# A change to a kernel

A Trainium2 kernel in raw Bass. Each change is traced through the code before it is run; then its result is given, and at the end why.

## The inputs

From the reference program:

~~~python
D_MODEL = 1024
BATCH = 1
SEQ = 256
DEPTH = 2
PLE_DIM = 256
SC_WIDTH = 512
SC_CONV = 3
GLA_HEADS = 4
GLA_DK = 64
GLA_DV = 128
GLA_GATE_RANK = 16
GLA_TAU = 16.0
GLA_CHUNK = 64
MLA_HEADS = 4
MLA_NOPE = 128
MLA_ROPE = 64
MLA_V = 128
MLA_Q_RANK = 256
MLA_KV_RANK = 128
ROPE_THETA = 10000.0
Q_BLOCK = 128
N_GROUPS = 8
EXPERTS_PER_GROUP = 8
N_EXPERTS = N_GROUPS * EXPERTS_PER_GROUP
TOP_K = 2
EXPERT_HIDDEN = 256
MOE_BLOCK = 128
DN_ALPHA = (2 * DEPTH) ** 0.25
DN_BETA = (8 * DEPTH) ** -0.25
LN_EPS = 1e-5
RMS_EPS = 1e-6
GLA_QK = GLA_HEADS * GLA_DK
GLA_VW = GLA_HEADS * GLA_DV
MLA_QK = MLA_NOPE + MLA_ROPE
MLA_VW = MLA_HEADS * MLA_V
IN_SPLIT_SIZES = (SC_WIDTH, SC_WIDTH, SC_WIDTH,
                  GLA_QK, GLA_QK, GLA_VW, GLA_GATE_RANK, GLA_VW,
                  MLA_Q_RANK, MLA_KV_RANK, MLA_ROPE,
                  D_MODEL, D_MODEL, D_MODEL)
BR_WIDTH = SC_WIDTH + GLA_VW + MLA_VW
kernel_name = "hybrid_conv_gla_mla_hmoe_deepnorm"
~~~

The reference program's inputs, by name, type and shape:

~~~text
x: float32 [1, 256, 1024]
p: float32 [2, 1, 256, 256]
positions: int32 [1, 256]
ln0_g: float32 [1024]
ln0_b: float32 [1024]
w_in: float32 [2, 1024, 6608]
w_conv: float32 [2, 3, 512]
w_gla_gate: float32 [2, 16, 256]
b_gla_gate: float32 [2, 256]
gla_norm_g: float32 [2, 128]
mla_q_norm_g: float32 [2, 256]
mla_kv_norm_g: float32 [2, 128]
w_uq: float32 [2, 256, 768]
w_ukv: float32 [2, 128, 1024]
w_br: float32 [2, 1536, 1024]
w_o: float32 [2, 1024, 1024]
ln1_g: float32 [2, 1024]
ln1_b: float32 [2, 1024]
w_grp: float32 [2, 1024, 8]
b_grp: float32 [2, 8]
w_exp: float32 [2, 1024, 8, 8]
b_exp: float32 [2, 8, 8]
w_gate: float32 [2, 64, 1024, 256]
w_up: float32 [2, 64, 1024, 256]
w_down: float32 [2, 64, 256, 1024]
ln2_g: float32 [2, 1024]
ln2_b: float32 [2, 1024]
w_ple_gate: float32 [2, 1024, 1024]
b_ple_gate: float32 [2, 1024]
w_ple_up: float32 [2, 256, 1024]
ln3_g: float32 [2, 1024]
ln3_b: float32 [2, 1024]
~~~

## The kernel

This version passes the check below. Parts that the changes do not touch are left out, as marked.

~~~python
from contextlib import ExitStack
import numpy as np
import concourse.bass as bass
from concourse import mybir
F32 = mybir.dt.float32
I32 = mybir.dt.int32
U32 = mybir.dt.uint32
ALU = mybir.AluOpType
ACT = mybir.ActivationFunctionType
AX = mybir.AxisListType
D, SEQ, DEPTH, PLE = 1024, 256, 2, 256
T, K = SEQ // 128, D // 128
# ... lines 13 to 16 left out
NG, EPG, NE, HID = 8, 8, 64, 256
# ... lines 18 to 29 left out
RING = 12
SLOT = 2048
GROUPS = NE // 4
# ... lines 33 to 40 left out
BRANCHES = ("a", "c", "b")
# ... lines 42 to 50 left out
assert len(JOBS) % 4 == 0
JOBS_OF = [len([j for j in JOBS[p::4] if j != "none"]) for p in range(4)]
UNITS = ["lat0", "lat1", "gr0", "gr1", "gqk0", "gqk1", "gv0", "gv1", "uq", "ukv", "ab0", "ab1", "ac0", "ac1",
# ... lines 54 to 57 left out
MOE0 = len(UNITS)
MOE_UNITS = ALLG * 12
TAIL = ["p", "pup", "pgw00", "pgw01", "pgw10", "pgw11", "bple", "ln2", "ln3"]
TAIL0 = MOE0 + MOE_UNITS
PER_LAYER = TAIL0 + len(TAIL)
OVERG = OVER // 4
MID = GROUPS // 2
LAST_DOWN = range(MOE0 + 12 * (ALLG - 1) + 8, MOE0 + 12 * ALLG)
SIG, MERGED, EARLY, LATE, XSLOT = RING + 1, RING, RING + 2, RING + 8, RING + 9
# ... lines 67 to 98 stand in the diff
        for q, slot in enumerate(slots):
            prev.append(last.get(slot))
            last[slot] = 1 + L * PER_LAYER + q
            table = over_landings if MOE0 + 12 * MID <= q < MOE0 + 12 * (MID + OVERG) else landings
            s, n = divmod(q - MOE0, 12)
            if 0 <= s < ALLG:
                n0, n1 = next(run for run in runs[s % 2] if run[0] <= n < run[1])
                leader = slots[q - n + n0]
                if n == n0 or loaded_singly(s, n):
                    table[leader] = table.get(leader, 0) + 1
                land.append(landings.get(leader, 0))
                over.append(over_landings.get(leader, 0))
                if n == n1 - 1:
                    land[q - n + n0], over[q - n + n0] = land[q], over[q]
            else:
                landings[slot] = landings.get(slot, 0) + 1
# ... lines 115 to 121 stand in the diff
SMALL_LOADS = 17
IDLE = {"first LayerNorm": 2, "first x": 1, "first xT": 0, "router": 0, "second LayerNorm": 6, "last hidden": 4, "last weights": 1, "last down": 1}
ROUND_LINKS, OVER_LINKS, TABLE_LINKS = 0, 0, 15
PAIRS = (MID - 2) // 2
def build(nc, a):
    ctx = ExitStack()
    with ctx:
        def sb(name, shape, dt=F32):
# ... lines 130 to 137 stand in the diff
        smask = sb("smask", [128, 128])
        tri = sb("tri", [128, 128])
        ones = sb("ones", [128, 128])
        iota = sb("iota", [128, NE])
        iota32m = sb("iota32m", [128, 7])
        cos = sb("cos", [128, T, ROPE // 2])
        sin = sb("sin", [128, T, ROPE // 2])
        pads = sb("pads", [128, 2560])
        qpad = pads[:, 0:1024].rearrange("p (h n) -> p h n", h=GH)
        ATm = pads[:, 1024:2048].rearrange("p (b n) -> p b n", b=T * GH)
        krp = pads[:, 2048:2560].rearrange("p (t i n) -> p t i n", t=T, i=2)
        mats = sb("mats", [128, 1288])
        wlr = mats[:, 0:128].rearrange("p (k n) -> p k n", k=K)
        gnorm = mats[:, 128:256]
        wr = mats[:, 256:832].rearrange("p (k n) -> p k n", k=K)
# ... lines 153 to 155 left out
        vecT = sb("vecT", [128, 65])
        lnT = sb("lnT", [128, 16])
        st = sb("st", [128, 64])
        minus_half = sb("minus_half", [128, 8])
        st6 = sb("st6", [128, T, 2, 6])
        mv = sb("mv", [128, T, 2])
        rstd = sb("rstd", [128, T])
        NS = 19592
        S = sb("scratch", [128, NS])
        used = [0]
        def area(n):
            o = used[0]
            used[0] += n
            assert used[0] <= NS, used[0]
# ... lines 170 to 218 left out
        slot0 = NS - 9 * SLOT
# ... lines 220 to 229 left out
        ln0rows = S[0:16, oK:oK + 128]
# ... lines 231 to 234 left out
        ws = {b: v2(oM if b == "a" else oKr, SLOT) for b in BRANCHES}
        xs_rv = [v2(oQ + 512 * i, 4, 128) for i in range(4)]
        xs_cx = [v2(o, 4, 128) for o in (oM + 2048, oM + 2560, oM + 3072, oAc)]
        t1_rv, t1_cx = v2(oYa, SLOT), v2(oM, SLOT)
# ... lines 239 to 243 left out
        assert oSt >= slot0 + 3 * SLOT and oSt + 3584 <= slot0 + 5 * SLOT
        glrT = za[:, 0, :]
        router_sums = v2(oAc, 2 * NLG)
        wr_bias = v2(oAc + 2 * NLG, K, NLG)
        x1T_of = [xT[:, :, 0:128], pads[:, 0:1024].rearrange("p (k n) -> p k n", k=K)]
        gmask_f = qk[:, 0, 0:128]
        used[0] = 0
        Pw = [v2(area(256), T, 128) for _ in range(2)]
        NR = 4 * (ALLG + 1)
        rankx = v2(area(T * NR), T, NR)
        wx = v2(area(T * NR), T, NR)
        by_group = v2(0, T, NE)
        nov = v2(area(NE), NE)
        cum = v2(area(NE), NE)
        ov = v2(area(4 * OVER), 4, OVER)
        cnt = v2(area(NE), NE)
        assert used[0] <= slot0
        xgT = pads[:, 0:1024].rearrange("p (k n) -> p k n", k=K)
# ... lines 262 to 268 stand in the diff
        rt = pads[:, 1168:1296].rearrange("p (t n) -> p t n", t=T)
        asg = pads[:, 1296:1424].rearrange("p (t n) -> p t n", t=T)
        alpha_ident = pads[:, 1424:1552]
        big = [pads[:, 1024 * i:1024 * i + 1024].rearrange("p (a b) -> p a b", a=OVER) for i in range(2)]
        oe = sb("oe", [128, OVER + 1], I32)
        idx = sb("idx", [128, 4, 8], U32)
        used[0] = slot0 + 2 * SLOT
# ... lines 276 to 278 left out
        ps = ctx.enter_context(nc.psum_tensor("ps", [128, 8, 512], F32))
        full = [sem(f"job_full{p}") for p in range(4)]
        free = [sem(f"job_free{p}") for p in range(4)]
        leaders = {layer["slots"][MOE0 + 12 * s + n0] for layer in PLAN for s in range(2) for n0, n1 in layer["runs"][s]}
        landed = {i: sem(f"landed{i}") for i in range(SLOTS) if i < RING or i in leaders}
        over_landed = {i: sem(f"over_landed{i}") for i in sorted(leaders)}
        ring_free = sem("ring_free")
# ... lines 286 to 318 left out
        h_full, silu_ready, h_ready = sem("h_full"), sem("silu_ready"), sem("h_ready")
        ht_full, ht_ready = sem("ht_full"), sem("ht_ready")
        y_low, y_full, y_ready, y_high = sem("y_low_full"), sem("y_full"), sem("y_ready"), sem("y_high")
# ... lines 322 to 341 left out
        def pair(name):
            p = job(name)[0]
            return ps[:, 2 * p:2 * p + 2, :].rearrange("p a b -> p (a b)")
        def half(name, i):
            return ps[:, 2 * job(name)[0] + i, :]
# ... lines 347 to 357 left out
            p, i = job(name)
            eng.wait_ge(free[p], L * JOBS_OF[p] + (i + 2))
        def unit_pos(name):
            return UNITS.index(name) if name in UNITS else TAIL0 + TAIL.index(name)
        def slot_ap(i):
# ... lines 363 to 379 stand in the diff
            return PLAN[L]["slots"][MOE0 + 12 * s + run_of(L, s, n)[0]]
        def unit(name, L):
            return slot_ap(PLAN[L]["slots"][unit_pos(name)])
        def wait_unit(eng, name, L):
            q = unit_pos(name)
            eng.wait_ge(landed[PLAN[L]["slots"][q]], 16 * PLAN[L]["land"][q])
        def wait_ln3(eng, L):
            if L:
                wait_unit(eng, "ln3", L - 1)
            else:
                eng.wait_ge(landed[PLAN[0]["carried"]], 16)
# ... lines 391 to 395 left out
        def alone(eng):
            eng.sem_inc(passed, 1)
# ... lines 398 to 406 left out
        def power(L, what, t=0):
# ... lines 408 to 411 left out
        def _(sp):
            def issue(q, L, src, dst):
                wait_slot(q, L)
                sp.dma_start(dst, src).then_inc(landed[PLAN[L]["slots"][q]], 16)
            def wait_slot(q, L):
                slot, prev = PLAN[L]["slots"][q], PLAN[L]["prev"][q]
                if prev is not None:
                    sp.wait_ge(ring_free, prev + 1)
                elif slot == XSLOT:
                    once(sp, "xp_ready", L)
                    once(sp, "acc_begun", L)
                elif slot == SIG:
                    sp.wait_ge(sig_used, 6 * L + 6)
                elif slot == MERGED:
                    wait_full(sp, "mT1_hi", L)
                elif slot in (EARLY + 1, EARLY + 2):
                    sp.wait_ge(sig_used, 6 * L + 6)
                elif slot == EARLY + 5:
                    wait_full(sp, "ybT", L)
                elif slot >= RING:
                    reader = unit_pos("wbr_b1" if slot == LATE else f"gate_{BRANCHES[-1]}01")
                    sp.wait_ge(ring_free, 1 + L * PER_LAYER + reader + 1)
            def w_rows(w, L, r0, nk, c0, nc_):
                return w[L:L + 1, r0:r0 + 128 * nk, c0:c0 + nc_].rearrange("l (k p) n -> p (l k) n", p=128)
            def rows_unit(q, L, w, r0, nk, c0, nc_):
                dst = slot_ap(PLAN[L]["slots"][q])[:, 0:nk * nc_].rearrange("p (k n) -> p k n", k=nk)
                issue(q, L, w_rows(w, L, r0, nk, c0, nc_), dst)
            def small_loads(L):
# ... lines 440 to 446 left out
                sp.dma_start(gnorm[:, :], a["gla_norm_g"][L:L + 1, :].to_broadcast([128, DV])).then_inc(small, 16)
# ... lines 448 to 453 left out
                sp.dma_start(br[:, 0:NG], a["b_grp"][L:L + 1, :].to_broadcast([128, NG])).then_inc(small, 16)
                sp.dma_start(br[:, NG:NLG], a["b_exp"][L:L + 1, :].to_broadcast([128, NE])).then_inc(small, 16)
# ... lines 456 to 460 left out
            for L in range(DEPTH):
                for q, name in enumerate(UNITS):
                    if q == 4:
                        if L == 0:
                            sp.dma_start(slot_ap(PLAN[0]["carried"]), a["ln0"].rearrange("g d -> (g d)").unsqueeze(0)
                                         .to_broadcast([128, 2 * D])).then_inc(landed[PLAN[0]["carried"]], 16)
# ... lines 467 to 475 left out
                    elif name.startswith("gate_"):
                        c0 = C_GATE + D * BROW[name[5]] + 512 * int(name[6])
                        rows_unit(q, L, a["w_in"], 512 * int(name[7]), 4, c0, 512)
                    elif name.startswith("wbr_"):
                        rows_unit(q, L, a["w_br"], 512 * BROW[name[4]], 4, 512 * int(name[5]), 512)
                    elif name.startswith("wo_"):
                        rows_unit(q, L, a["w_o"], 512 * int(name[4]), 4, 512 * int(name[3]), 512)
                    elif name == "ln1":
# ... lines 484 to 499 stand in the diff
                        experts = [L * NE + 4 * m + j for j in range(4)]
                    else:
# ... lines 502 to 511 stand in the diff
                        for n0, n1 in [run for run in PLAN[L]["runs"][m % 2] if run[0] < 4]:
                            q = MOE0 + 12 * m + n0
                            if h == 0:
                                sp.wait_ge(half_gate, L + 1)
                            else:
                                sp.wait_ge(ring_free, max(PLAN[L]["prev"][q:q + n1 - n0]) + 1)
                            alone(sp)
                            src = a["w_gate"][experts + n0:experts + n1, :, :].rearrange("e (p k) n -> p e (k n)", k=K)
                            c = slice(1024 * h, 1024 * h + 1024)
                            sp.dma_start(run_ap(PLAN[L]["slots"][q:q + n1 - n0])[:, :, c], src[:, :, c]).then_inc(
                                early_gate if h == 0 else landed[leader_of(L, m, n0)], 16)
                GATE, UP, GATE_UP, DOWN_LO, DOWN_HI = range(4), range(4, 8), range(8), range(8, 10), range(10, 12)
                def load_pairs(m, first=0):
                    with sp.Fori(first, PAIRS) as g:
                        for uu in range(2):
                            load_part(m + uu, GATE_UP, g)
                            load_part(m + uu - 1, DOWN_HI, g)
                            load_part(m + uu, DOWN_LO, g)
# ... lines 530 to 541 left out
                alone(sp)
                n_over = sp.value_load(oe[0:1, OVER:OVER + 1], min_val=0, max_val=OVER)
                with sp.If(n_over > 0):
                    load_part(MID - 1, DOWN_HI)
                    once(sp, "table_ready", L)
                    alone(sp)
                    with sp.Fori(0, OVERG // 2) as g:
                        for uu in range(2):
# ... lines 550 to 556 stand in the diff
                    load_part(MID - 1, DOWN_HI)
                    sp.sem_inc(ring_free, 12 * OVERG)
                    for q in range(MOE0 + 12 * MID, MOE0 + 12 * (MID + OVERG)):
                        sp.sem_inc(over_landed[leader_of(L, *divmod(q - MOE0, 12))], 16)
                load_part(MID, DOWN_LO)
                load_pairs(MID + 1)
# ... lines 563 to 565 left out
                for c, o, size in ((0, 0, D), (1, 0, 512), (1, 512, 512)):
                    for n in range(4):
                        if c == 0:
                            wait_slot(LAST_DOWN[n], L)
                        slot, e = PLAN[L]["slots"][LAST_DOWN[n]], L * NE + 4 * (GROUPS - 1) + n
                        src = a["w_down"][e:e + 1, :, :].rearrange("e (p c) n -> p c (e n)", c=2)
                        sp.dma_start(slot_ap(slot)[:, D * c + o:D * c + o + size], src[:, c, o:o + size]).then_inc(
                            landed[leader_of(L, ALLG - 1, 8 + n)] if c == 0 else (last_quarter if o else last_parts), 16)
                for i, name in enumerate(TAIL):
                    q = TAIL0 + i
                    if name in ("ln2", "ln3"):
                        issue(q, L, a[name][L:L + 1, :, :].rearrange("l g d -> l (g d)")
                              .to_broadcast([128, 2 * D]), slot_ap(PLAN[L]["slots"][q]))
                    elif name == "p":
                        rows_unit(q, L, a["p"], 0, T, 0, PLE)
                    elif name == "pup":
                        rows_unit(q, L, a["w_ple_up"], 0, 2, 0, D)
                    elif name.startswith("pgw"):
                        rows_unit(q, L, a["w_ple_gate"], 512 * int(name[4]), 4, 512 * int(name[3]), 512)
                    elif name == "bple":
                        issue(q, L, a["b_ple_gate"][L:L + 1, :].to_broadcast([128, D]),
                              slot_ap(PLAN[L]["slots"][q])[:, 0:D])
# ... lines 588 to 594 left out
        def _(pool):
# ... lines 596 to 603 left out
            pool.memset(ident[:, :], 0.0).then_inc(pool_chain, 1)
# ... lines 605 to 637 left out
            for L in range(DEPTH):
# ... lines 639 to 642 left out
                for i in range(3):
                    for t in range(T):
                        rsqrt_of_norm(L, f"ln{i + 1}", t, 6 * L + 2 * i + t + 3)
                    if i == 1 and L + 1 < DEPTH:
                        for t in range(T):
                            wait_full(pool, f"acc{t}", L)
                        pool.memset(pads[:, :], 0.0).then_inc(pads_zero, 1)
        @block.tensor
        def _(pe):
            mm = pe.matmul
# ... lines 653 to 696 left out
            def flush(ins):
                if pending[0]:
                    ins.then_inc(ring_free, pending[0])
                    pending[0] = 0
            def product(out, lhsT, rhs, more=False, signal=None):
                last = lhsT.shape[1] - 1
                for k in range(last + 1):
                    ins = mm(out, lhsT[:, k, :], rhs[:, k, :], start=(k == 0 and not more), stop=(k == last),
                             skip_group_check=True)
# ... lines 706 to 752 left out
            pe.transpose(ps[:, 6, 0:16], ln0rows, ident[0:16, 0:16]).then_inc(ln0_full, 1)
# ... lines 754 to 757 left out
            for L in range(DEPTH):
# ... lines 759 to 986 left out
                def gate(n, b):
# ... lines 988 to 1189 left out
                pe.sem_inc(ring_free, pending[0])
                pending[0] = 0
                r, counts = half("rank", 0)[:, 0:NE], half("rank", 1)[:, 256:256 + NE]
                mm(r, ones[:, :], asg[:, 0, :], start=True, stop=False, skip_group_check=True)
                once(pe, "asg_ready", L)
                mm(r, tri[:, :], asg[:, 1, :], start=False, stop=True, skip_group_check=True).then_inc(second_rank, 1)
                mm(counts, ones[:, :], asg[:, 0, :], start=True, stop=False, skip_group_check=True)
                end_job("rank", mm(counts, ones[:, :], asg[:, 1, :], start=False, stop=True, skip_group_check=True))
                begin_acc(1, 1).then_inc(ev["acc_begun"], 1)
                def slot_of(s, n, arrived, count, step):
                    q = MOE0 + 12 * s + n
                    n0, n1 = run_of(L, s, n)
                    if n == n0:
                        turn = 16 * PLAN[L][count][q]
                        each = 16 * (n1 - n0 if count == "over" else 1) * (1 if n < 10 else 2)
                        pe.wait_ge(arrived[leader_of(L, s, n)], turn if isinstance(step, int) else step * each + turn)
                    return slot_ap(PLAN[L]["slots"][q])
                def gather(c, pb):
                    pe.wait_ge(P_ready, c)
                    for k in range(K):
                        for t in range(T):
                            ins = mm(ps[:, k // 4, (k % 4) * 128:(k % 4) * 128 + 128], xT[:, k, 128 * t:128 * t + 128],
                                     Psel[pb][:, t, :], start=(t == 0), stop=(t == T - 1))
# ... lines 1213 to 1217 left out
                    pe.wait_ge(xg_d, c)
                def gate_up(s, arrived, count, step=0, first=False, between=None, taken=None):
                    for i in range(2):
                        w = [slot_of(s, 4 * i + j, arrived, count, step).rearrange("p (k n) -> p k n", k=K)
                             for j in range(4)]
                        for k in range(K):
# ... lines 1224 to 1236 stand in the diff
                            ins.then_inc(ring_free, 4)
# ... lines 1238 to 1246 stand in the diff
                    ins.then_inc(ht_full, 1)
                def weight_transposes(c, pb):
# ... lines 1249 to 1255 stand in the diff
                        slots = [PLAN[L]["slots"][q] for q in LAST_DOWN]
# ... lines 1257 to 1264 stand in the diff
                                if n0 == run_of(L, s, n0)[0]:
                                    pe.wait_ge(landed[leader_of(L, s, n0)], 16 * PLAN[L]["land"][q])
# ... lines 1267 to 1273 stand in the diff
                                ins.then_inc(ring_free, 3)
                        if cc == 1:
                            ins.then_inc((y_low, y_full)[n], 1)
                def combination(t, n):
                    return mm(half(f"acc{t}", n), PwT[:, 128 * t:128 * t + 128], ysb[:, n * 512:n * 512 + 512],
                              start=False, stop=True, skip_group_check=True)
                def combine(c, alone_behind=False):
                    pe.wait_ge(y_ready, c)
                    pe.wait_ge(pwt_ready, c)
                    for t in range(T):
                        for n in range(2):
                            if t == 0 and n == 1:
# ... lines 1286 to 1292 stand in the diff
                    pe.wait_ge(pwt_ready, c)
                    combination(0, 0).then_inc(ring_free, 1)
                    combination(1, 0).then_inc(low_combined, 1)
                    p_transposes()
                    pe.wait_ge(y_high, c)
                    end_job("acc0", combination(0, 1))
                    end_job("acc1", combination(1, 1))
                def p_transposes():
# ... lines 1301 to 1303 left out
                    for i in range(2):
                        for t in range(T):
                            o = i * SEQ + t * 128
                            ins = pe.transpose(pair("pTr")[:, o:o + 128], pin[:, t, i * 128:i * 128 + 128], ident[:, :])
                    end_job("pTr", ins)
                def section(s0, ends):
                    c0 = L * ALLG + s0
                    first = s0 == 0
                    def turn(uu, c, step, last=False):
                        gather(c + 2, (uu + 1) % 2)
                        hidden_transposes(c + 1)
                        gather_taken(c + 2)
                        if uu == 1:
                            pe.wait_ge(early_gate, 16 * sum(run[0] < 4 for layer in PLAN[:L + 1] for run in layer["runs"][0]))
                        weight_transposes(c + 1, uu % 2)
                        down(s0 + uu, landed, "land", step)
                        if last:
                            def between():
                                combine(c + 1)
                            gate_up(s0 + uu + 1, landed, "land", step, between=between)
                        else:
                            gate_up(s0 + uu + 1, landed, "land", step)
# ... lines 1326 to 1330 left out
                        gather(c0 + 1, 0)
                    gate_up(s0, landed, "land", first=True, taken=c0 + 1)
                    with pe.Fori(0, PAIRS) as g:
                        for uu in range(2):
                            turn(uu, g * 2 + (c0 + uu), g)
# ... lines 1336 to 1342 stand in the diff
                    down(s0 + MID - 1, landed, "land", parted=ends)
                    if ends:
                        last_combine(c0 + MID)
                    else:
                        combine(c0 + MID, True)
                section(0, False)
                once(pe, "over_ready", L)
                alone(pe)
                n_over = pe.value_load(oe[0:1, OVER:OVER + 1], min_val=0, max_val=OVER)
                with pe.If(n_over > 0):
                    with pe.Fori(0, OVERG // 2) as g:
                        for uu in range(2):
                            c = g * 2 + (L * ALLG + MID + uu + 1)
                            gather(c, 0)
                            gather_taken(c)
                            gate_up(MID + uu, over_landed, "over", g, first=True)
                            hidden_transposes(c)
                            weight_transposes(c, 0)
                            down(MID + uu, over_landed, "over", g)
                            combine(c, True)
                with pe.Else():
                    pe.drain()
                    for sm in (gathered_low, gathered, pwt_full, h_full, ht_full, y_low, y_full, combined):
                        pe.sem_inc(sm, OVERG)
                section(MID + OVERG, True)
                def ple_up(n, t):
# ... lines 1369 to 1371 left out
                    for k in range(2):
                        ins = mm(half(f"pu{n}", t), pT[:, k, 128 * t:128 * t + 128],
# ... lines 1374 to 1409 left out
        def _(act):
# ... lines 1411 to 1444 left out
            for L in range(DEPTH):
# ... lines 1446 to 1519 left out
                act.mul(alpha_ident, ident[:, :], ALPHA).then_inc(ev["alpha_ready"], 1)
# ... lines 1521 to 1536 left out
                act.copy(pair("logit0"), unit("ln1", L)[:, 0:D]).then_inc(gain_ready, 1)
# ... lines 1538 to 1557 left out
                def take_gather(c):
                    act.wait_ge(gathered_low, c)
                    act.copy(xgT[:, 0:4, :].rearrange("p k n -> p (k n)"), ps[:, 0, :]).then_inc(xg_a, 1)
                def take_silu(c):
                    act.wait_ge(h_full, c)
                    act.activation(silu, ps[:, 2, 0:256], ACT.Silu).then_inc(silu_ready, 1)
                def take_hidden(c):
                    act.wait_ge(ht_full, c)
                    act.copy(hT.rearrange("p c n -> p (c n)"), ps[:, 3, 0:256]).then_inc(ht_ready, 1)
                def take_down(c):
                    act.wait_ge(y_low, c)
                    act.copy(ysb[:, 0:512], ps[:, 0, :]).then_inc(y_ready, 1)
# ... lines 1570 to 1601 left out
                for t in range(T):
                    for n in range(2):
# ... lines 1604 to 1613 left out
                        if (t, n) == (0, 1) and L + 1 == DEPTH:
                            wait_unit(act, "ln3", L)
                            act.copy(pair("pg00"), unit("ln3", L)[:, 0:D]).then_inc(last_gain, 1)
        @block.vector
        def _(dve):
# ... lines 1619 to 1660 left out
            dve.tensor_copy(lnT[:, :], ps[:, 6, 0:16]).then_inc(lnT_ready, 1)
# ... lines 1662 to 1689 left out
            for L in range(DEPTH):
# ... lines 1691 to 1772 left out
                last = bcum.rearrange("p i (c n) -> p i c n", c=4)[:, :, :, 63]
# ... lines 1774 to 1846 left out
                def mask_and_max(t, name, sct, n):
                    wait_full(dve, name, L)
                    p2 = 2 * job(name)[0]
                    src = ps[:, p2:p2 + 2, 0:2 * n].rearrange("p b (h n) -> p b h n", h=2)
                    dst = sct.rearrange("p (b h) n -> p b h n", b=2)
# ... lines 1852 to 2001 left out
                def branch_out(n, b):
                    g, last = 3 * L + n, n == len(BRANCHES) - 1
                    pa, pb = half(f"br_{b}0", 0), half(f"br_{b}0", 1)
                    pc, pd = half(f"br_{b}1", 0), half(f"br_{b}1", 1)
                    def arrived(i):
# ... lines 2007 to 2067 left out
                for n, b in enumerate(BRANCHES):
                    pa, pb = half(f"gate_{b}P", 0), half(f"gate_{b}P", 1)
# ... lines 2070 to 2185 left out
                def rank(t):
# ... lines 2187 to 2197 left out
                    link(dve.tensor_scalar(rankx[:, t, 0:NE], rankx[:, t, 0:NE], 1.0, None, ALU.subtract))
                def one_hot(t, col, pb):
                    o = Psel[pb][:, t, :].rearrange("p (j r) -> p j r", j=4)
                    iota_b = iota[:, 0:32].unsqueeze(1).to_broadcast([128, 4, 32])
                    return dve.tensor_tensor(o, rankx[:, t, col].unsqueeze(2).to_broadcast([128, 4, 32]), iota_b,
# ... lines 2203 to 2212 left out
                one_hot(0, slice(0, 4), 0).then_inc(first_P, 1)
# ... lines 2214 to 2221 left out
                one_hot(1, slice(0, 4), 0).then_inc(P_ready, 1)
                wait_full(dve, "rank", L)
                done("rank", dve.tensor_copy(cnt, half("rank", 1)[:, 256:256 + NE]))
                dve.memset(rankx[:, :, NE + OVER:NR], -1.0)
                dve.memset(wx[:, :, NE + OVER:NR], 0.0)
                wait_read(dve, "rank", L)
                dve.wait_ge(P_ready, L * ALLG + 1)
                def build_P(col, pb, n):
                    for t in range(T):
                        ins = one_hot(t, col, pb)
                    ins.then_inc(P_ready, 1)
                    dve.wait_ge(P_ready, n)
                def weigh_P(col, pb):
                    for t in range(T):
                        ins = dve.tensor_tensor(Pw[pb][:, t, :].rearrange("p (j r) -> p j r", j=4),
                                                Psel[pb][:, t, :].rearrange("p (j r) -> p j r", j=4),
                                                wx[:, t, col].unsqueeze(2).to_broadcast([128, 4, 32]), ALU.mult)
                    ins.then_inc(weights_ready, 1)
                once(dve, "etop_ready", L)
                once(dve, "gexp_ready", L)
                link(dve.scalar_tensor_tensor(rt[:, :, 23:24], rt[:, :, 19:20], 1.0, rt[:, :, 17:18], ALU.add, ALU.mult))
                link(dve.reciprocal(rt[:, :, 23:24], rt[:, :, 23:24]))
                link(dve.tensor_tensor(rt[:, :, 24:25], rt[:, :, 23:24], rt[:, :, 19:20], ALU.mult))
                for t in range(T):
                    dve.tensor_scalar(wx[:, t, 0:NE], iota[:, :], rt[:, t, 25:26], rt[:, t, 23:24], ALU.is_equal, ALU.mult)
                    ins = dve.tensor_scalar(PwT[:, 64 * t:64 * t + 64], iota[:, :], rt[:, t, 26:27], rt[:, t, 24:25],
                                            ALU.is_equal, ALU.mult)
                link(ins)
                link(dve.tensor_tensor(wx[:, :, 0:NE], wx[:, :, 0:NE], PwT[:, 0:128].rearrange("p (t e) -> p t e", t=2), ALU.add))
                weigh_P(slice(0, 4), 0)
                def table():
                    i16 = iota[:, 0:OVER].unsqueeze(2).to_broadcast([128, OVER, NE])
                    def over_e(ap):
                        return ap.unsqueeze(1).to_broadcast([128, OVER, NE])
                    link(dve.tensor_tensor_scan(cum, ones[:, 0:NE], nov, 0.0, ALU.mult, ALU.add))
# ... lines 2257 to 2262 left out
                    signal("table_ready", dve.tensor_scalar(oe[:, 0:OVER], ov[:, 0, :], float(NE - 1), None, ALU.min))
                    link(dve.tensor_tensor(big[0], over_e(iota[:, :]),
                                           ov[:, 0, :].unsqueeze(2).to_broadcast([128, OVER, NE]), ALU.is_equal))
                    for t in range(T):
                        link(dve.tensor_tensor(big[1], big[0], over_e(rankx[:, t, 0:NE]), ALU.mult))
                        link(dve.tensor_reduce(rankx[:, t, NE:NE + OVER], big[1], AX.X, ALU.add))
                        dve.tensor_tensor(rankx[:, t, NE:NE + OVER], rankx[:, t, NE:NE + OVER], ov[:, 2, :],
                                          ALU.subtract)
                        link(dve.tensor_tensor(big[1], big[0], over_e(wx[:, t, 0:NE]), ALU.mult))
                        link(dve.tensor_reduce(wx[:, t, NE:NE + OVER], big[1], AX.X, ALU.add))
# ... lines 2273 to 2282 stand in the diff
                def take_down(c):
                    dve.wait_ge(y_full, c)
                    dve.tensor_copy(ysb[:, 512:1024], ps[:, 1, :]).then_inc(y_high, 1)
                def count_overfull():
                    link(dve.tensor_scalar(nov, cnt, 32.0, None, ALU.is_gt))
                    for m in range(2, 8):
# ... lines 2289 to 2291 left out
                def section(s0, m0):
                    c0 = L * ALLG + s0
                    take_gather(c0 + 1)
                    build_P(slice(4 * m0 + 4, 4 * m0 + 8), 1, c0 + 2)
                    weigh_P(slice(4 * m0 + 4, 4 * m0 + 8), 1)
# ... lines 2297 to 2299 left out
                    alone(dve)
                    with dve.Fori(0, PAIRS) as g:
                        ch.base, ch.c = g * ROUND_LINKS + begun, 0
                        for uu in range(ROUND):
                            c = g * ROUND + (c0 + uu + 1)
                            take_hidden(c)
# ... lines 2306 to 2308 left out
                            build_P(bass.ds(g * (4 * ROUND) + 4 * (m0 + uu + 2), 4), uu, c + 2)
                            weigh_P(bass.ds(g * (4 * ROUND) + 4 * (m0 + uu + 2), 4), uu)
                        assert ch.c == ROUND_LINKS
                    ch.base, ch.c = begun + PAIRS * ROUND_LINKS, 0
                    take_hidden(c0 + MID - 1)
# ... lines 2314 to 2320 stand in the diff
                start = ch.base + ch.c
                n_over = dve.value_load(oe[0:1, OVER:OVER + 1], min_val=0, max_val=OVER)
                with dve.If(n_over > 0):
                    ch.base, ch.c = start, 0
                    dve.wait_ge(combined, L * (ALLG - 1) + MID)
                    table()
                    alone(dve)
                    assert ch.c == TABLE_LINKS
                    with dve.Fori(0, OVERG) as g:
                        ch.base, ch.c = g * OVER_LINKS + (start + TABLE_LINKS), 0
                        c = g + (L * ALLG + MID + 1)
                        build_P(bass.ds(g * 4 + NE, 4), 0, c)
                        weigh_P(bass.ds(g * 4 + NE, 4), 0)
                        take_gather(c)
                        take_hidden(c)
                        take_PwT(c)
                        take_down(c)
                        assert ch.c == OVER_LINKS
                with dve.Else():
                    dve.drain()
                    for sm, n in ((P_ready, 1), (weights_ready, 1), (xg_d, 1), (pwt_ready, 1), (y_high, 1), (h_ready, 1)):
# ... lines 2342 to 2345 left out
                build_P(slice(4 * MID, 4 * MID + 4), 0, L * ALLG + MID + OVERG + 1)
                weigh_P(slice(4 * MID, 4 * MID + 4), 0)
# ... lines 2348 to 2409 left out
                last = L + 1 == DEPTH
# ... lines 2411 to 2454 left out
~~~

## The check

Each version is built for the chip and then run in the instruction-level simulator with its race detector on. The run must end, and the outputs must be finite and agree with the reference within bounds. A version can fail by a data race, a semaphore race, a deadlock, NaN or inf, wrong values, a read of memory that it has not written, or a refusal by the build. The simulator fills memory that was never written with NaN and refuses most reads of bytes that still belong to an earlier tile.

## Change 1, to the kernel above

~~~diff
--- before.py
+++ after.py
@@ -67,32 +67,37 @@
 SLOTS = RING + 10
 def split_runs(slots):
     runs, n = [], 0
-    for end in (4, 8, 10, 12):
+    for end in (4, 8):
         while n < end:
             m, step = n + 1, None
-            while m < end and XSLOT not in (slots[m - 1], slots[m]) and (slots[m] < RING) == (slots[n] < RING):
+            while m < end and (slots[m] < RING) == (slots[n] < RING):
                 d = slots[m] - slots[m - 1]
                 if d <= 0 or step not in (None, d):
                     break
                 step, m = d, m + 1
             runs.append((n, m))
             n = m
+    for n in (8, 10):
+        assert slots[n + 1] - slots[n] == 1 or (slots[n], slots[n + 1]) == (RING - 1, XSLOT)
+        runs.append((n, n + 2))
     return runs
+def place_of(j):
+    return 2 * (j % 2) + j // 2
 def loaded_singly(s, n):
     return s == 0 or (s == 1 and n < 10) or MID <= s < MID + OVERG or (s == ALLG - 1 and n >= 8)
 def plan():
-    order, last, landings, over_landings, layers = list(range(RING)), {}, {}, {}, []
+    order, last, landings, over_landings, layers = [(i - MOE0) % RING for i in range(RING)], {}, {}, {}, []
     last[order[-1]], landings[order[-1]] = 0, 1
     for L in range(DEPTH):
         r = [order[(MOE0 + i) % RING] for i in range(RING)]
-        gate = [[EARLY + 5, r[0], r[1], r[2]], [EARLY + 1, EARLY + 2, MERGED, SIG]]
+        gate = [[LATE, r[0], r[1], r[2]], [EARLY + 1, EARLY + 2, MERGED, SIG]]
         up = [[r[3], r[4], EARLY, EARLY + 3], r[7:11]]
-        down = [[r[5], r[6], EARLY + 4, LATE], [r[11], XSLOT, EARLY + 4, LATE]]
+        down = [[r[5], r[6], EARLY + 4, EARLY + 5], [r[11], XSLOT, EARLY + 4, EARLY + 5]]
         runs = [split_runs(gate[i] + up[i] + down[i]) for i in range(2)]
         slots = [order[q % RING] for q in range(MOE0)]
         for s in range(ALLG):
             slots += gate[s % 2] + up[s % 2] + down[s % 2]
-        slots += [r[0], r[1], r[2], r[3], r[4], r[5], r[7], r[8], r[9]]
+        slots += r[0:9]
         prev, land, over = [], [], []
         for i in range(RING, SLOTS):
             last[i] = None
@@ -115,7 +120,7 @@
                 land.append(landings[slot])
                 over.append(0)
         carried = order[-1]
-        order = [r[10], r[11], r[6], r[0], r[1], r[2], r[3], r[4], r[5], r[7], r[8], r[9]]
+        order = r[9:12] + r[0:9]
         layers.append(dict(slots=slots, prev=prev, land=land, over=over, carried=carried, runs=runs))
     return layers
 PLAN = plan()
@@ -130,8 +135,9 @@
             return ctx.enter_context(nc.sbuf_tensor(name, shape, dt))
         def sem(name):
             return ctx.enter_context(nc.semaphore(name))
-        ring = sb("ring", [128, RING, SLOT])
-        x = sb("x", [128, T, D])
+        ring_x = sb("ring_x", [128, RING + 1, SLOT])
+        ring = ring_x[:, 0:RING, :]
+        x = ring_x[:, RING, :].rearrange("p (t d) -> p t d", t=T)
         xT = sb("xT", [128, K, SEQ])
         ident = sb("ident", [128, 128])
         gmask = sb("gmask", [128, 128], I32)
@@ -262,7 +268,9 @@
         ysb = mats[:, 0:1024]
         silu = pads[:, 1024:1280]
         hperm = pads[:, 1280:1536].rearrange("p (c n) -> p c n", c=2)
+        hquarter = pads[:, 1280:1536].rearrange("p (c n) -> p c n", c=4)
         hT = pads[:, 1536:1792].rearrange("p (c n) -> p c n", c=2)
+        hT_pair = pads[:, 1536:1792].rearrange("p (c n) -> p c n", c=4)
         PwT = pads[:, 1792:2048]
         Psel = [pads[:, 2048 + 256 * i:2304 + 256 * i].rearrange("p (t n) -> p t n", t=T) for i in range(2)]
         lg = pads[:, 1024:1168].rearrange("p (t n) -> p t n", t=T)
@@ -363,17 +371,20 @@
             if i < RING:
                 return ring[:, i, :]
             if i == XSLOT:
-                return x.rearrange("p t d -> p (t d)")
+                return ring_x[:, RING, :]
             o = slot0 + SLOT * (i - RING)
             return S[:, o:o + SLOT]
         def run_ap(slots):
             step = slots[1] - slots[0] if len(slots) > 1 else 1
             if slots[0] < RING:
                 return ring[:, slots[0]:slots[-1] + 1:step, :]
-            if slots[0] == XSLOT:
-                return slot_ap(XSLOT).unsqueeze(1)
             o = RING
             return v2(slot0, 9, SLOT)[:, slots[0] - o:slots[-1] - o + 1:step, :]
+        def double_ap(L, s, n):
+            i = PLAN[L]["slots"][MOE0 + 12 * s + n]
+            if i < RING:
+                return ring_x[:, i:i + 2, :].rearrange("p a n -> p (a n)")
+            return S[:, slot0 + SLOT * (i - RING):slot0 + SLOT * (i - RING + 2)]
         def run_of(L, s, n):
             return next(run for run in PLAN[L]["runs"][s % 2] if run[0] <= n < run[1])
         def leader_of(L, s, n):
@@ -484,16 +495,35 @@
                         issue(q, L, a["ln1"][L:L + 1, :, :].rearrange("l g d -> l (g d)")
                               .to_broadcast([128, 2 * D]), slot_ap(PLAN[L]["slots"][q]))
                 def load(s, n, count, experts, arrived, step=None, skipped=0):
-                    q, w = MOE0 + 12 * s + n, (a["w_gate"], a["w_up"], a["w_down"])[n // 4]
+                    q, w = MOE0 + 12 * s + n, (a["w_gate"], a["w_up"])[n // 4]
                     if loaded_singly(s, n) and PLAN[L]["prev"][q] is None:
                         wait_slot(q, L)
                     else:
                         last_reader = max(PLAN[L]["prev"][q:q + count]) + 1 - skipped
                         sp.wait_ge(ring_free, last_reader if step is None else step + last_reader)
                     alone(sp)
-                    src = w[bass.ds(experts[n % 4], count), :, :]
-                    src = src.rearrange("e (p k) n -> p e (k n)", k=K if n < 8 else 2)
+                    src = w[bass.ds(experts[n % 4], count), :, :].rearrange("e (p k) n -> p e (k n)", k=K)
                     sp.dma_start(run_ap(PLAN[L]["slots"][q:q + count]), src).then_inc(arrived[leader_of(L, s, n)], 16)
+                def load_down(s, n, count, experts, arrived, step=None, skipped=0):
+                    q, n0 = MOE0 + 12 * s + n, run_of(L, s, n)[0]
+                    if loaded_singly(s, n) and PLAN[L]["prev"][q] is None:
+                        wait_slot(q, L)
+                    else:
+                        written = slice(q, q + 1) if step is None and count == 1 else slice(q - n + n0, q - n + n0 + 2)
+                        last_reader = max(PLAN[L]["prev"][written]) + 1 - skipped
+                        sp.wait_ge(ring_free, last_reader if step is None else step + last_reader)
+                    alone(sp)
+                    if step is not None and count == 1:
+                        half_rows = slice(64 * (n % 2), 64 * (n % 2) + 64)
+                        src = a["w_down"][bass.ds(experts[n % 4], 1), :, :].rearrange("e (p c) n -> (e p) (c n)", c=4)
+                        dst = double_ap(L, s, n0)[half_rows, :]
+                    else:
+                        src = a["w_down"][bass.ds(experts[n0 % 4], 2), :, :].rearrange("e (p c) n -> (e p) (c n)", c=4)
+                        dst = double_ap(L, s, n0)
+                        if count == 1:
+                            half = slice(SLOT * (n - n0), SLOT * (n - n0) + SLOT)
+                            src, dst = src[:, half], dst[:, half]
+                    sp.dma_start(dst, src).then_inc(arrived[leader_of(L, s, n)], 16)
                 def load_part(m, part, g=None, skipped=0):
                     s = m if m < MID else m + OVERG
                     if g is None:
@@ -502,10 +532,11 @@
                         experts = [g * 8 + (L * NE + 4 * m + j) for j in range(4)]
                     for n in part:
                         n0, n1 = run_of(L, s, n)
+                        load_run = load if n < 8 else load_down
                         if loaded_singly(s, n):
-                            load(s, n, 1, experts, landed, None, skipped)
+                            load_run(s, n, 1, experts, landed, None, skipped)
                         elif n == n0:
-                            load(s, n, n1 - n0, experts, landed, None if g is None else g * 24, skipped)
+                            load_run(s, n, n1 - n0, experts, landed, None if g is None else g * 24, skipped)
                 def load_gate_by_halves(m):
                     experts = L * NE + 4 * m
                     for h in range(2):
@@ -550,7 +581,7 @@
                             es = [sp.value_load(oe[0:1, bass.ds(g * 8 + (4 * uu + j), 1)], min_val=0, max_val=NE - 1)
                                   for j in range(4)]
                             for n in range(12):
-                                load(MID + uu, n, 1, [e + L * NE for e in es], over_landed, g * 24)
+                                (load if n < 8 else load_down)(MID + uu, n, 1, [e + L * NE for e in es], over_landed, g * 24)
                     load_part(MID, GATE_UP)
                 with sp.Else():
                     load_part(MID, GATE_UP, None, 12 * OVERG)
@@ -1224,13 +1255,13 @@
                             if taken is not None and i == 0 and k % 4 == 0:
                                 pe.wait_ge(xg_a if k == 0 else xg_d, taken)
                             for j in range(4):
-                                ins = mm(ps[32 * j:32 * j + 32, 2, i * 256:i * 256 + 256],
+                                ins = mm(ps[32 * place_of(j):32 * place_of(j) + 32, 2, i * 256:i * 256 + 256],
                                          xgT[:, k, 32 * j:32 * j + 32], w[j][:, k, :],
                                          start=(k == 0), stop=(k == K - 1))
                                 if (s, i, k, j) == (0, 0, 3, 3):
                                     ins.then_inc(half_gate, 1)
                                 if i == 0 and k == 0 and j == 0 and not first:
-                                    ins.then_inc(ring_free, 1)
+                                    ins.then_inc(ring_free, 2)
                                 if i == 1 and k == K - 1 and j == 2:
                                     ins.then_inc(ring_free, 3)
                         if i == 0:
@@ -1238,9 +1269,15 @@
                             if between is not None:
                                 between()
                     ins.then_inc(h_full, 1)
-                def hidden_transposes(c):
+                def hidden_transposes(c, parted=False):
                     pe.wait_ge(h_ready, c)
-                    for cc in range(2):
+                    for cc in range(0 if parted else 4):
+                        for r in (slice(0, 64), slice(64, 128)):
+                            ins = mm(ps[r, 3, 64 * cc:64 * cc + 64], hquarter[r, cc, :], ident[r, r],
+                                     start=True, stop=True, skip_group_check=True)
+                            if cc == 0 and r.start == 0:
+                                ins.then_inc(ring_free, 1)
+                    for cc in range(2 if parted else 0):
                         ins = pe.transpose(ps[:, 3, 128 * cc:128 * cc + 128], hperm[:, cc, :], ident[:, :])
                         if cc == 0:
                             ins.then_inc(ring_free, 1)
@@ -1249,7 +1286,8 @@
                     pe.wait_ge(ht_ready, c)
                     pe.wait_ge(weights_ready, c)
                     for t in range(T):
-                        ins = pe.transpose(ps[:, 3, 256 + 128 * t:384 + 128 * t], Pw[pb][:, t, :], ident[:, :])
+                        ins = pe.transpose(ps[:, 3, 256 + 128 * t:384 + 128 * t],
+                                           Pw[pb][:, t, :].rearrange("p (j r n) -> p r j n", j=2, r=2), ident[:, :])
                     ins.then_inc(pwt_full, 1)
                 def down(s, arrived, count, step=0, parted=False):
                     if parted:
@@ -1257,8 +1295,21 @@
                         w = [slot_ap(slot).rearrange("p (c n) -> p c n", c=2) for slot in slots]
                         order = [(n, cc) for cc in range(2) for n in range(2)]
                     else:
-                        w = [slot_of(s, 8 + j, arrived, count, step).rearrange("p (c n) -> p c n", c=2) for j in range(4)]
-                        order = [(n, cc) for n in range(2) for cc in range(2)]
+                        for n0 in (8, 10):
+                            slot_of(s, n0, arrived, count, step)
+                        pairs = [double_ap(L, s, n0).rearrange("p (c n) -> p c n", c=4) for n0 in (8, 10)]
+                        for n in range(2):
+                            for cc in range(4):
+                                for j in range(4):
+                                    r = slice(64 * (j % 2), 64 * (j % 2) + 64)
+                                    o = 32 * place_of(j)
+                                    ins = mm(ps[o:o + 32, n, :], hT_pair[r, cc, 32 * (j // 2):32 * (j // 2) + 32],
+                                             pairs[j // 2][r, cc, n * 512:n * 512 + 512], start=(cc == 0), stop=(cc == 3),
+                                             skip_group_check=True)
+                                    if n == 1 and cc == 3 and j == 2:
+                                        ins.then_inc(ring_free, 2)
+                            ins.then_inc((y_low, y_full)[n], 1)
+                        order = []
                     for n, cc in order:
                         if parted and (n, cc) == (0, 0):
                             for n0, q in zip(range(8, 12), LAST_DOWN):
@@ -1267,7 +1318,8 @@
                         elif parted and cc == 1:
                             pe.wait_ge((last_parts, last_quarter)[n], 64 * (L + 1))
                         for j in range(4):
-                            ins = mm(ps[32 * j:32 * j + 32, n, :], hT[:, cc, 32 * j:32 * j + 32],
+                            o = 32 * place_of(j)
+                            ins = mm(ps[o:o + 32, n, :], hT[:, cc, o:o + 32],
                                      w[j][:, cc, n * 512:n * 512 + 512], start=(cc == 0), stop=(cc == 1),
                                      skip_group_check=parted)
                             if n == 1 and cc == 1 and j == 2:
@@ -1286,7 +1338,7 @@
                                 pe.wait_ge(y_high, c)
                             ins = combination(t, n)
                             if alone_behind and t == 0 and n == 0:
-                                ins.then_inc(ring_free, 1)
+                                ins.then_inc(ring_free, 2)
                     ins.then_inc(combined, 1)
                 def last_combine(c):
                     pe.wait_ge(y_ready, c)
@@ -1336,7 +1388,7 @@
                     turn(MID - 2, c0 + MID - 2, 0, ends)
                     idle = ps[:, 0, 0:128].rearrange("p (a n) -> p a n", a=1)
                     keep_clock(idle, IDLE["last hidden"] if ends else 0)
-                    hidden_transposes(c0 + MID)
+                    hidden_transposes(c0 + MID, ends)
                     keep_clock(idle, IDLE["last weights"] if ends else 0)
                     weight_transposes(c0 + MID, 1)
                     keep_clock(idle, IDLE["last down"] if ends else 0)
@@ -2273,10 +2325,11 @@
                 def take_gather(c):
                     dve.wait_ge(gathered, c)
                     dve.tensor_copy(xgT[:, 4:8, :].rearrange("p k n -> p (k n)"), ps[:, 1, :]).then_inc(xg_d, 1)
-                def take_hidden(c):
+                def take_hidden(c, parted=False):
                     dve.wait_ge(silu_ready, c)
-                    dve.tensor_tensor(hperm.rearrange("p c q -> p q c"), silu.rearrange("p (q c) -> p q c", c=2),
-                                      ps[:, 2, 256:512].rearrange("p (q c) -> p q c", c=2), ALU.mult).then_inc(h_ready, 1)
+                    h, n = (hperm, 2) if parted else (hquarter, 4)
+                    dve.tensor_tensor(h.rearrange("p c q -> p q c"), silu.rearrange("p (q c) -> p q c", c=n),
+                                      ps[:, 2, 256:512].rearrange("p (q c) -> p q c", c=n), ALU.mult).then_inc(h_ready, 1)
                 def take_PwT(c):
                     dve.wait_ge(pwt_full, c)
                     dve.tensor_copy(PwT, ps[:, 3, 256:512]).then_inc(pwt_ready, 1)
@@ -2314,7 +2367,7 @@
                     take_gather(c0 + MID)
                     take_PwT(c0 + MID - 1)
                     take_down(c0 + MID - 1)
-                    take_hidden(c0 + MID)
+                    take_hidden(c0 + MID, s0 > 0)
                     take_PwT(c0 + MID)
                     take_down(c0 + MID)
                 section(0, 0)
~~~

### Trace

1. The hunks, in order.
- Plan: `split_runs` pairs units 8-9 and 10-11 and adds `place_of`. The ring order is rotated, LATE and EARLY+5 swap roles, and the tail takes `r[0:9]`.
- `ring_x` holds the ring and x side by side. `hquarter` and `hT_pair` are four-chunk views of existing pads columns. `double_ap` spans two slots.
- `load_down` loads w_down with c=4, 64 partitions per expert.
- PE: `gate_up` quadrants are permuted, its `ring_free` increment goes 1→2, and `hidden_transposes` uses 64-row matmuls into bank 3. `weight_transposes` permutes columns. `down` uses 64-row matmuls into banks 0 and 1 and releases 2. `combine` releases 2.
- DVE: `take_hidden` gains a `parted` form.

2. Plan, layer 0. `order[i]=(i-MOE0)%12`, so `r[i]=order[(MOE0+i)%12]=i`. The down pairs are (5,6), (11,XSLOT) and (EARLY+4,EARLY+5), and all meet the new assert. For layer 1, order is 9,10,11,0..8, so `r[i]=(MOE0+i+9)%12`. This equals i only if MOE0%12=3. The UNITS list is partly left out. The visible name families give 14+12 gate+6 wbr+4 wo+ln1=37. A third two-unit conv projection, which three SC_WIDTH splits suggest, makes 39, and 39%12=3. The assert holds on that count, though unseen lines decide it.

3. Carried slot. `order[-1]` is 8 in layer 0 if MOE0%12=3. The tail's ninth unit, ln3, takes r[8]=8, and layer 1's `order[-1]` is r[8]=8. `wait_ln3` and `carried` agree.

4. Does LATE as the first gate slot deadlock SP? Its first load goes to `wait_slot`, which waits for the `wbr_b1` reader. SP has issued every pre-MoE unit by then, and PE reads wbr_b1 without any group weight; pending releases are flushed by `pe.sem_inc(ring_free, pending[0])` ahead of rank. There is no cycle. EARLY+5 keeps its own `ybT` wait. Whether a tail buffer placed from `slot0 + 2 * SLOT` reaches EARLY+5 stands in left-out lines.

5. x moves into `ring_x[:, RING, :]`. XSLOT's first load is s=1, n=9; its prev is None, so `xp_ready` and `acc_begun` are still waited. `double_ap` for slot 11 is `ring_x[:, 11:13, :]`, which is r11 and x. For n=8 alone, `written=slice(q,q+1)` and only columns 0:2048 are written, so x is not touched early. Total SBUF is unchanged.

6. Weight layout. For a pair, `"(e p) (c n)"` with c=4 gives 2×64 partitions by 4096 columns. A single load takes `src[:, half]`, the same columns for both experts. An over load takes 64 rows for one expert across both slots, with `n%2` choosing the half; its wait takes the max over both slots' prev. Experts 8,9 map to partitions 0:64 and 64:128; 10,11 likewise. The DMA shapes match: [64,4096], [128,4096] or [128,2048].

7. Landing counts. EARLY+4 leads n=10: s=0 adds two increments and s=1 adds one DMA, so land is 2 and 3. Group 2 needs 16*4=64, and `step*each+turn` with step 1 is 32+32=64. Group 3 needs 80: 48+32. Units 8-9 advance 16 per round. In the over path each group adds 2 to the leader: for n=10 a round adds 64, equal to 16*2*2; for n=8 it adds 32. The Else branch adds 16 per unit to `leader_of`, the same total. `landed[XSLOT]` may no longer exist, but every visible increment of `landed` by a group's load goes through the leader. How the first section's opening groups are issued is left out.

8. Releases per group. `gate_up` gives 4 then 3, and hidden gives 1, total 8. `down` gives 2 at (n=1,cc=3,j=2), and the next `gate_up` gives 2 at its first matmul: 12. In section 0's last group and in the over loop, `combine(...,True)` gives the 2. The final group keeps 3 in the parted `down` plus 1 in `last_combine`. Could the 2 at j=2 free a slot still read by j=1? The pair 8-9 is read by j=0 and 1, earlier in program order, and the Trainium skill's TensorE page says matmuls start and complete in program order. Both slots of a pair are released together.

9. Deadlock over the pair 10-11: its reload for group m waits on the 2 released by `gate_up(m)`, whose weights SP issues first (`GATE_UP` precedes `DOWN_HI`). Group 7's reload waits on `gate_up(7)` in the last turn. In the over loop the release comes from `combine`, which needs only that group's own data. No cycle arises.

10. Hidden arithmetic. `place_of` is 0,2,1,3, so bank 2 quadrants hold j0,j2,j1,j3. `hquarter[p,c,q]` is hidden unit 4q+c, and the weight row is 4p+c: a match. With r=0:64, `mm` gives out[q, token] with columns j0 then j2; r=64:128 gives j1 then j3. `hT_pair[r, cc, 32*(j//2):...]` selects j exactly. Operands start at partition 0 or 64 on both sides, and the output lands at `32*place_of(j)`. ACT's copy of 256 columns covers 4×64.

11. Does a start flag wipe a neighbour? In `down`, each j owns one quadrant of bank n, with start at cc=0 only. In bank 3 every block is a single matmul, so cleared bits leave the earlier data intact.

12. Do different row tiles collide in one bank? In `down`, rows 0:64 write quadrants 0 and 1 and rows 64:128 write 2 and 3; the hidden matmuls split the same way. The PSUM page measures the TensorE collision on one bank × quadrant, which never happens between these two row tiles. It also quotes a broader vendor warning for a whole bank, so this remains the riskiest hardware point; whether the simulator enforces that is not stated.

13. Combination weights. `(j r n) -> p r j n` moves expert 2a+b to place 2b+a, which is `place_of`. PwT rows therefore match ysb partitions. The operand has three free dims with unit inner step; builder acceptance of that shape in `transpose` cannot be read here.

14. Parted agreement. DVE uses `s0 > 0`, PE uses `ends`; both are true only for the second section's last group. There hT comes from whole 128-row transposes, so columns lie in place order, and `hT[:, cc, o:o + 32]` with output `o` agrees. Over groups use the four-chunk form on both engines. The WAR chain for hperm, hT and bank 3 keeps `h_ready`, `ht_full`, `ht_ready` and `pwt_ready`.

15. No fault follows from the printed lines. The riskiest access is the pair spanning r11 and x, closed by the per-slot wait for n=8 and the XSLOT waits for n=9, with `slot_of` requiring both landings. Residual doubt lies in the MOE0 alignment, the multi-dim transpose operand, mixed row tiles and hidden tail buffers. The forecast is a pass.

Verdict before the run: it passes the check (chance of passing: 77 in 100).

### Result

The version was refused by the build.

~~~text
AssertionError: matmul: the stationary operand (lhsT) lowers to [[19592, 128], [32, 2], [64, 2], [1, 32]], which must be a [K, M] pattern with exactly one free dimension (got 4 dims including the partition dim); slice or rearrange lhsT so its free dims merge (the compiler back end: "RHS AP can only have one free dimension")
  line 1400, in _: section(0, False)
  line 1387, in section: turn(uu, g * 2 + (c0 + uu), g)
  line 1370, in turn: weight_transposes(c + 1, uu % 2)
  line 1289, in weight_transposes: ins = pe.transpose(ps[:, 3, 256 + 128 * t:384 + 128 * t],
~~~

## Trying a fix

Step 13 left this operand's shape open; the build now refuses it. In the message, 19592 is the row of `scratch`, where `Pw` lies, and 128 its partitions. The change's view `"p (j r n) -> p r j n"` adds [32, 2] for r, [64, 2] for j and [1, 32] for n. Steps 32, 64, 1 do not merge, while the stationary operand may have one free dimension. A repair must still put expert j's weights in quadrant `place_of(j)`, since `ysb` now has that order. Permuting the output does so: each 32-column block of `Pw` is contiguous and can be written to its own quadrant. Permuting in `weigh_P` would instead give a VectorE operand three free dimensions. Other printed stationary slices, of `hquarter`, `hT_pair`, `hT` and `PwT`, each have one.

~~~diff
--- before.py
+++ after.py
@@ -1287,6 +1287,8 @@
                     pe.wait_ge(weights_ready, c)
                     for t in range(T):
-                        ins = pe.transpose(ps[:, 3, 256 + 128 * t:384 + 128 * t],
-                                           Pw[pb][:, t, :].rearrange("p (j r n) -> p r j n", j=2, r=2), ident[:, :])
+                        for j in range(4):
+                            o = 32 * place_of(j)
+                            ins = mm(ps[o:o + 32, 3, 256 + 128 * t:384 + 128 * t], Pw[pb][:, t, 32 * j:32 * j + 32],
+                                     ident[:, :], start=True, stop=True, skip_group_check=True)
                     ins.then_inc(pwt_full, 1)
                 def down(s, arrived, count, step=0, parted=False):
~~~

Each stationary operand is now 128 by 32 with unit step, as in `gate_up`, and the four outputs fill the same 128 rows in place order. Every write is a complete product, so cleared bits harm nothing, and `pwt_full` still rises once, on the last. The new risk is small. More weighs on what the refusal hid: the 64-row matmuls of `down`, their mixed row tiles within one bank, and the races and releases that no run has tested. Chance of passing: 73 in 100.

The patched version passed the check.

The run confirms that the 32-column blocks build, and that the change with them ends without a reported race and with values in bounds; the patched version was not run on a chip. The patch cures the fault: both sides of the permutation remain, and no wait is added. It gives up one transpose per `t`, using four matmuls instead, so eight per group where two stood. The check asks for no other repair.

## Why change 1 failed

The rule that decides the case is the builder's own: a stationary operand has one free dimension, so the steps of a permuted view must merge. The Trainium skill's TensorE page makes the data of the old transpose that operand. Before the change `Pw[pb][:, t, :]` went in plainly, one run of 128 columns, and no permutation was needed because the quadrants of `ysb` stood in expert order.

On a chip. The build refuses this version, so no program exists and nothing reaches a chip.

The trace in hindsight. Step 13 met the exact line and left it open: "builder acceptance of that shape in `transpose` cannot be read here". It counted "three free dims with unit inner step" but did not ask which operand this is. The TensorE page of the Trainium skill gives a transpose as `out = in.T @ identity` and a matmul as `lhsT.T @ rhs`, so the data is the stationary operand. The other stationary operands printed in the changed code, such as `hquarter[r, cc, :]` and the `hT_pair` slices, each have one free dimension, a contrast that should have raised the weight of the doubt. Step 15 then listed it among the residual doubts and still forecast a pass. The refusal came before any simulation, so it tested nothing in step 12. The patched version keeps those row-tile matmuls and passes the check, which leaves the vendor's broader warning about a whole bank undecided for a chip.

To carry over. When a change permutes columns on the data input of a tensor-engine transpose, write out its steps and counts and check that they merge to one free dimension, because that input is the stationary operand. If they do not, look for the permutation in the placing of the output blocks or in the earlier vector write instead.
